# A change to a kernel

A Trainium2 kernel in raw Bass. Each change is traced through the code before it is run; then its result is given, and at the end why.

## The inputs

From the reference program:

~~~python
D_MODEL = 1024
BATCH = 1
SEQ = 128
DEPTH = 1
DEC_BATCH = 1
DEC_SEQ = 1024
PAST_LEN = 128
GRID_W = 64
CONV_WIDTH = D_MODEL // 2
MLSTM_HEADS = 4
MLSTM_DH = (D_MODEL // 2) // MLSTM_HEADS
MLSTM_W = MLSTM_HEADS * MLSTM_DH
MLSTM_CHUNK = 64
N_DIRS = 2
IN_COLS = 3 * CONV_WIDTH + 4 * MLSTM_W + 2 * N_DIRS * MLSTM_HEADS
PEER_HEADS = 8
PEER_DQ = 256
PEER_NKEYS = 128
PEER_N = PEER_NKEYS * PEER_NKEYS
PEER_TOPK = 16
PEER_BLOCK = 128
EPS = 1e-6
kernel_name = 'hymba_shortconv_bimlstm_peer_dit_step'
_drawn_inputs = setup_inputs
def setup_inputs(seed: int = 0) -> dict:
    key = jax.random.key(seed)
    ks = jax.random.split(key, 24)
    nrm = jax.random.normal
    D = D_MODEL
    f = jnp.float32
    return {
        'x_prompt': nrm(ks[0], (BATCH, SEQ, D), f),
        'x_sample': nrm(ks[1], (DEC_BATCH, DEC_SEQ, D), f),
        'state_C': 0.5 * nrm(ks[2], (DEC_BATCH, DEPTH, N_DIRS, MLSTM_HEADS, MLSTM_DH, MLSTM_DH), f),
        'state_n': 0.5 * nrm(ks[3], (DEC_BATCH, DEPTH, N_DIRS, MLSTM_HEADS, MLSTM_DH), f),
        'state_m': nrm(ks[4], (DEC_BATCH, DEPTH, N_DIRS, MLSTM_HEADS), f),
        'c': nrm(ks[5], (DEC_BATCH, D), f),
        'c_ctx': nrm(ks[6], (D,), f),
        'w_ada': 0.5 * D ** -0.5 * nrm(ks[7], (DEPTH, D, 6 * D), f),
        'b_ada': 0.01 * nrm(ks[8], (DEPTH, 6 * D), f),
        'g_norm1': 1.0 + 0.01 * nrm(ks[9], (DEPTH, D), f),
        'w_in': D ** -0.5 * nrm(ks[10], (DEPTH, D, IN_COLS), f),
        'b_igate': 0.1 * nrm(ks[11], (DEPTH, N_DIRS, MLSTM_HEADS), f),
        'b_fgate': 3.0 + 0.1 * nrm(ks[12], (DEPTH, N_DIRS, MLSTM_HEADS), f),
        'conv_w': 3.0 ** -0.5 * nrm(ks[13], (DEPTH, 3, CONV_WIDTH), f),
        'conv_b': 0.01 * nrm(ks[14], (DEPTH, CONV_WIDTH), f),
        'g_mlstm': 1.0 + 0.01 * nrm(ks[15], (DEPTH, MLSTM_HEADS, MLSTM_DH), f),
        'w_out': D ** -0.5 * nrm(ks[16], (DEPTH, D, D), f),
        'g_norm2': 1.0 + 0.01 * nrm(ks[17], (DEPTH, D), f),
        'peer_wq': D ** -0.5 * nrm(ks[18], (DEPTH, D, PEER_HEADS * PEER_DQ), f),
        'peer_k1': (PEER_DQ // 2) ** -0.5 * nrm(ks[19], (DEPTH, PEER_NKEYS, PEER_DQ // 2), f),
        'peer_k2': (PEER_DQ // 2) ** -0.5 * nrm(ks[20], (DEPTH, PEER_NKEYS, PEER_DQ // 2), f),
        'peer_u': D ** -0.5 * nrm(ks[21], (DEPTH, PEER_N, D), f),
        'peer_v': 0.3 * nrm(ks[22], (DEPTH, PEER_N, D), f),
        'g_final': 1.0 + 0.01 * nrm(ks[23], (D,), f),
    }
def setup_inputs(seed=0):
    import zlib
    import numpy as np
    out = dict(_drawn_inputs(seed))
    spreads = {}
    factors = {'state_C': 33.956,
     'state_n': 51.495,
     'state_m': 22.08,
     'g_norm1': 2.841,
     'conv_b': 44.738,
     'g_mlstm': 64.0,
     'g_norm2': 60.64,
     'g_final': 32.042}
    for name, (base, spread) in spreads.items():
        noise = np.random.default_rng([zlib.crc32(name.encode()), seed]).standard_normal(out[name].shape)
        drawn = base * np.exp(spread * noise) if base else spread * noise
        out[name] = __import__('jax').numpy.asarray(drawn.astype(out[name].dtype))
    for name, factor in factors.items():
        out[name] = (out[name] * factor).astype(out[name].dtype)
    return out
~~~

## The kernel

This version passes the check below. Parts that the changes do not touch are left out, as marked.

~~~python
from contextlib import ExitStack
import concourse.bass as bass
from concourse import mybir
ALU = mybir.AluOpType
ACT = mybir.ActivationFunctionType
F32 = mybir.dt.float32
U32 = mybir.dt.uint32
X = mybir.AxisListType.X
P = 128
D = 1024
KC = D // P
NT = 9
TOK = NT * P
BANK = 512
HEADS = 4
DH = 128
GRID = 64
PH = 8
TOPK = 16
KEYS = 128
EPS = 1e-6
LOW = -1.0e30
DROPPED = -3.0e38
# ... lines 24 to 29 stand in the diff
        nc.scalar.copy(spot[:, 0:1], t["ident"][:, 0:1])
    elif engine == "pool":
        return nc.gpsimd.tensor_tensor(spot[:, 1:2], t["ident"][:, 0:1], t["ident"][:, 0:1], ALU.add)
    else:
        nc.vector.memset(spot[:, 2:3], 0.0)
def modulation_stage(nc, ctx, t, ident, hT, room, gates, g_in, started):
    PIECES, SLOTS = 12, 4
    FIRST = 2 * D // BANK
    FULL, MODS = 2, 3
    ROWS = 3 * 32 + 2
    HALF = KC // 2
    with ExitStack() as own:
        def sb(name, shape):
            return own.enter_context(nc.sbuf_tensor(name, shape, F32))
        def psum(name, shape):
            return own.enter_context(nc.psum_tensor(name, shape, F32))
        def sem(name):
            return ctx.enter_context(nc.semaphore(name))
# ... lines 48 to 50 left out
        xt, square, st = sb("xt", [P, NT, D]), sb("square", [P, D]), sb("st", [P, NT, 4])
        g1, gain, shift = sb("g1", [P, KC]), sb("gain", [P, KC, 2]), sb("shift", [P, KC, 2])
        diag = sb("rstd_diag", [P, NT, P])
        ps_mod, ps_col = [psum(f"ps_mod{j}", [P, BANK]) for j in range(MODS)], psum("ps_col", [P, FIRST, P])
# ... lines 55 to 57 left out
        x_in = t["x_in"] = [sem(f"x_in{i}") for i in range(NT)]
# ... lines 59 to 67 left out
        with nc.Block() as block:
            @block.sync
            def _(sp):
# ... lines 71 to 88 left out
                for i in range(2, NT):
# ... lines 90 to 100 left out
            def _(pool):
# ... lines 102 to 104 left out
                nc.gpsimd.affine_select(out=ident[:], in_=ident[:], compare_op=ALU.is_equal, fill=0.0,
                                        base=0, pattern=[[-1, P]], channel_multiplier=1).then_inc(started, 1)
            @block.scalar
            def _(act):
# ... lines 109 to 123 left out
                for i in range(NT):
                    evict_low(i)
                    if i + 3 < NT:
                        root(i + 3)
            @block.tensor
            def _(pe):
# ... lines 130 to 160 left out
                for i in range(FULL, NT):
                    turn(i)
                    multiply(i + FIRST - FULL)
                for j in range(NT + FIRST - FULL, PIECES):
                    multiply(j)
            @block.vector
            def _(dve):
# ... lines 168 to 203 left out
                for j in range(2):
                    ks = slice(4 * j, 4 * j + 4)
                    column = ps_col[:, j, :].rearrange("p (q r) -> p q r", r=32)[:, :, 0:2]
                    nc.vector.tensor_copy(shift[:, ks], column)
                for j in range(2):
                    ks = slice(4 * j, 4 * j + 4)
                    column = ps_col[:, 2 + j, :].rearrange("p (q r) -> p q r", r=32)[:, :, 0:2]
                    nc.vector.scalar_tensor_tensor(out=gain[:, ks], in0=column, scalar=1.0,
                                                   in1=g1[:, ks].unsqueeze(2).to_broadcast([P, 4, 2]),
                                                   op0=ALU.add, op1=ALU.mult)
                dve.drain()
                nc.vector.memset(t["carry"][:, 2:3], 0.0).then_inc(gain_ready, 1)
                for i in range(NT):
                    evict_high(i)
                    if i + 3 < NT:
                        scale(i + 3)
                    if i:
                        bias(i + 3)
def mod_vector(t, cond, v):
    return t["mod"][cond, v * D:(v + 1) * D].partition_broadcast(P)
def context_stage(nc, ctx, t, ident, hT, gates, s, room, cx, og0, cg0):
    W = DH + 1
    HD = HEADS * DH
    NL = NT - 1
# ... lines 228 to 234 stand in the diff
        def sb(name, shape, dt=F32):
            return own.enter_context(nc.sbuf_tensor(name, shape, dt))
        def psum(name, shape):
            return own.enter_context(nc.psum_tensor(name, shape, F32))
        def sem(name):
            return ctx.enter_context(nc.semaphore(name))
        slab = room[:, 0:11 * TOK]
        def gate_row(n):
            return slab[0:HEADS, n * TOK:(n + 1) * TOK]
        gi, gf, lg = [gate_row(0), gate_row(1)], [gate_row(2), gate_row(3)], [gate_row(4), gate_row(5)]
        bsum, gmb, keep, low = gate_row(6), [gate_row(7), gate_row(8)], gate_row(9), gate_row(10)
        em, top = gi, lg[0]
        wo = slab[:, 0:KC * D].rearrange("p (k n) -> p k n", k=KC)
# ... lines 248 to 253 stand in the diff
        seen = vT[:].rearrange("p (d h n) -> p d h n", d=2, h=HEADS)
        kw = kT[:].rearrange("p (d h n) -> p d h n", d=2, h=HEADS)
        h2T = sb("ctx_h2T", [P, KC, P])
        cat = h2T[:]
        new, tmp = sb("new", [P, 2, HEADS, W]), sb("ctx_tmp", [P, HEADS, P])
        ends, newm = sb("ends", [HEADS, 3, NT]), sb("newm", [HEADS, 2])
        den, st = sb("ctx_den", [P, 2, HEADS]), sb("ctx_st", [P, 4])
        qs, sc = sb("ctx_qs", [P, 2, 2, P]), sb("ctx_sc", [P, 2, KEYS])
        keys = sb("ctx_keys", [P, 2, KEYS])
        val, ind = sb("ctx_val", [P, 2, TOPK]), sb("ctx_ind", [P, 2, TOPK], U32)
        work = sb("ctx_work", [P, 2 * TOPK * TOPK])
        cand, cand2 = work[:, 0:TOPK * TOPK], work[:, TOPK * TOPK:]
        sc2 = work[:, TOPK * TOPK:].rearrange("p (s k) -> p s k", s=2)
        onehot = work[:].rearrange("p (k j) -> p k j", j=TOPK)
        best, pos = sb("ctx_best", [P, TOPK]), sb("ctx_pos", [P, TOPK], U32)
        where, picked = sb("ctx_where", [P, 2, TOPK], U32), sb("ctx_picked", [P, 2, TOPK])
        iota, neg_best = sb("ctx_iota", [P, TOPK]), sb("ctx_neg_best", [P, 1])
        ex, z, expert = s["cex"], s["cz"], s["cexpert"]
        four = psum("ctx_four", [P, 4, BANK])
        gp = four[:].rearrange("p b n -> p (b n)")[:, 0:3 * BANK]
        ps_cols = four[:, 3]
        pp = [psum(f"ctx_pp{j}", [P, 2 * BANK]) for j in range(2)]
        def heads(b):
            return four[:, b].rearrange("p (h n) -> p h n", h=HEADS)
# ... lines 278 to 283 left out
        g_proj, g_forget, g_log, g_args = sem("g_proj"), sem("g_forget"), sem("g_log"), sem("g_args")
# ... lines 285 to 287 left out
        spread, argued, exped = sem("c_spread"), sem("c_argued"), sem("c_exped")
# ... lines 289 to 300 left out
        with nc.Block() as block:
            @block.sync
            def _(sp):
# ... lines 304 to 313 left out
                sp.wait_ge(g_args, 2)
                sp.dma_start(t["new_m"], newm[:]).then_inc(state_out, 16)
                sp.wait_ge(g_turned, 1)
                for a in range(2):
                    sp.dma_start(wo[:, :, a * BANK:(a + 1) * BANK],
                                 t["w_out"][:, :, a * BANK:(a + 1) * BANK]).then_inc(wo_in, 16)
# ... lines 320 to 327 left out
                sp.wait_ge(mixed, 1)
                for h in range(PH):
                    if h >= 4:
                        sp.wait_ge(q_done, h - 3)
                    sp.dma_start(wq[:, h % 4], t["wq"][:, :, h * 2 * P:(h + 1) * 2 * P]).then_inc(wq_in[h % 4], 16)
                    if h == 3:
                        sp.wait_ge(normed, 1)
                        sp.dma_start(t["x1c"], x1).then_inc(state_out, 16)
                sp.wait_ge(state_out, 16 * 12)
            @block.gpsimd
            def _(pool):
                nc.gpsimd.memset(select[:], 1.0)
                nc.gpsimd.memset(vtok[:, :, DH:W], 1.0)
                nc.gpsimd.memset(masks[:], 1.0)
                nc.gpsimd.iota(iota[:], pattern=[[1, TOPK]], base=0, channel_multiplier=0,
                               allow_small_or_imprecise_dtypes=True)
                pool.drain()
                nc.gpsimd.affine_select(out=masks[:, 0], in_=masks[:, 0], compare_op=ALU.is_ge, fill=0.0,
# ... lines 346 to 353 stand in the diff
                pool.wait_ge(chosen, 1)
                for k in range(cx["early"]):
                    nc.gpsimd.indirect_dma_start(
                        out=cx["ring"][k], out_offset=None, in_=t["uv_rows"],
                        in_offset=bass.IndirectOffsetOnAxis(ap=expert[:, 0, k:k + 1], axis=0),
                    ).then_inc(cx["rows_in"][k], 16)
            @block.tensor
            def _(pe):
                pe.wait_ge(t["g_in"], 48)
                for a, b in SPANS:
                    for k in range(KC):
                        last = nc.tensor.matmul(gp[:, a:b], wg[:, k, :], hT[:, k, a:b], start=(k == 0),
                                                stop=(k == KC - 1))
                last.then_inc(g_proj, 1)
                for n in range(HEADS):
                    if n >= 2:
                        pe.wait_ge(head_taken, n - 1)
                    for kind in range(KINDS):
# ... lines 372 to 376 left out
                def sides():
                    pe.wait_ge(gp_taken, 1)
                    pe.wait_ge(head_taken, HEADS)
                    for b, kind in ((0, K), (1, V)):
                        for h in range(HEADS):
                            last = nc.tensor.transpose(heads(b)[:, h], cp[:, kind, h], ident[:])
                        last.then_inc(sides_done, 1)
                    for h in range(HEADS):
                        last = nc.tensor.matmul(heads(2)[:, h], cp[:, K, h], cp[:, Q, h], start=True, stop=True)
                    last.then_inc(sides_done, 1)
                def project_half(n, kind, half):
                    if n >= 2:
                        pe.wait_ge(first_taken, n - 1)
                    a, b = half * BANK, (half + 1) * BANK
# ... lines 391 to 405 left out
                def numerators(d):
                    pe.wait_ge(ready, d + 1)
                    pe.wait_ge(num_taken, d + 1)
                    for h in range(HEADS):
                        last = nc.tensor.matmul(wide(0)[:, h // 2, h % 2], seen[:, d, h], vtok[:, h], start=True,
                                                stop=True)
                    last.then_inc(num_done, 1)
                sides()
                project_first(0, Q)
                pe.wait_ge(g_exp, 2)
                for d in range(2):
                    for kind, src in enumerate((gmb, em)):
                        for c in range(NT):
                            at = ((d * 2 + kind) * NT + c) * HEADS
                            last = nc.tensor.transpose(ps_cols[:, at:at + HEADS], src[d][:, c * P:(c + 1) * P],
                                                       ident[0:HEADS, 0:HEADS])
                last.then_inc(g_turned, 1)
                pe.wait_ge(consts, 1)
# ... lines 424 to 430 stand in the diff
                outer(0)
                numerators(0)
                outer(1)
                numerators(1)
                project_half(1, V, 0)
                pe.wait_ge(h_ready, 1)
                pe.wait_ge(kv_taken, 2)
                for h in range(HEADS):
                    last = nc.tensor.transpose(heads(2)[:, h], hsum[:, h], ident[:])
                last.then_inc(h_turned, 1)
                pe.wait_ge(num_taken, 3)
                pe.wait_ge(cat_ready, 1)
                pe.wait_ge(wo_in, 32)
                for a in range(2):
                    for k in range(KC):
                        last = nc.tensor.matmul(four[:, a], cat[:, k, :], wo[:, k, a * BANK:(a + 1) * BANK],
                                                start=(k == 0), stop=(k == KC - 1))
                last.then_inc(mixed, 1)
# ... lines 449 to 470 left out
                                                keys[:, half, :], start=True, stop=True)
                    last.then_inc(s_done, 1)
                pe.wait_ge(mix_read, 1)
                pe.wait_ge(h2T_ready, 1)
                pe.wait_ge(small_in, 48)
                query(0)
                for h in range(PH):
                    if h + 1 < PH:
                        query(h + 1)
                    score(h)
                    if h == 2:
                        project_first(2, K)
                    if h == 4:
                        project_first(3, OG)
                    if h == 6:
                        project_first(4, CG)
            @block.scalar
# ... lines 488 to 494 stand in the diff
                    act.wait_ge(kind_used, (n + 1) * KINDS)
                    src = pp[n % 2][:, 0:KINDS * P].rearrange("p (i n) -> p i n", i=KINDS)
                    nc.scalar.copy(cp[:, 0:3, h, :], src[:, 0:3])
                    nc.scalar.activation(cp[:, Q, h, :], src[:, Q], ACT.Copy, scale=float(DH) ** -0.5)
                    nc.scalar.copy(cp[:, K:OG + 1, h, :], src[:, K:OG + 1]).then_inc(head_taken, 1)
                act.wait_ge(g_forget, 1)
                for func, scale, bias in ((ACT.Abs, 1.0, 0.0), (ACT.Exp, -1.0, 0.0), (ACT.Ln, 1.0, 1.0)):
                    for d in range(2):
                        nc.scalar.activation(lg[d], gf[d] if func == ACT.Abs else lg[d], func, scale=scale, bias=bias)
                    act.drain()
                nc.scalar.copy(t["carry"][:, 0:1], ident[:, 0:1]).then_inc(g_log, 1)
                take_head(0)
                take_head(1)
                gate_exps(0)
                gate_exps(1)
                take_head(2)
                take_head(3)
                for b, out in ((0, ktok), (1, vtok[:, :, 0:DH]), (2, sT)):
                    act.wait_ge(sides_done, b + 1)
                    nc.scalar.copy(out, heads(b)).then_inc(sides_taken, 1)
# ... lines 515 to 517 left out
                by_kind = ps_cols[:, 0:16 * NT].rearrange("p (a b n) -> p a b n", a=2, b=2)
                flat_cols = cols[:].rearrange("p a b c h -> p a b (c h)")
                nc.scalar.activation(flat_cols[:, :, 0], by_kind[:, :, 0], ACT.Copy, scale=-1.0)
                nc.scalar.copy(flat_cols[:, :, 1], by_kind[:, :, 1]).then_inc(cols_ready, 1)
                for d in range(2):
                    act.wait_ge(argued, d + 1)
                    nc.scalar.activation(seen[:, d], seen[:, d], ACT.Exp).then_inc(exped, 1)
# ... lines 525 to 547 left out
                def soften(h):
                    act.wait_ge(chosen, h + 1)
                    nc.scalar.activation(ex[:, h], best[:], ACT.Exp, bias=neg_best[:],
                                         accum_out=z[:, h:h + 1]).then_inc(softened, 1)
                take_query(0)
                for h in range(PH):
# ... lines 554 to 556 left out
                    if h == 0:
                        act.wait_ge(first_done, 4)
                        nc.scalar.copy(vT[:], pp[1][:]).then_inc(first_taken, 1)
# ... lines 560 to 572 left out
            def _(dve):
# ... lines 574 to 577 left out
                nc.vector.memset(chunks(keep)[:, :, 0:1], 0.0)
                nc.vector.memset(chunks(low)[:, :, 0:1], LOW)
                dve.wait_ge(t["g_in"], 48)
                dve.wait_ge(g_proj, 1)
                for n, out in ((2, gf[0]), (3, gf[1]), (0, gi[0]), (1, gi[1])):
                    at = 32 * n
                    last = nc.vector.tensor_scalar(out, gp[at:at + HEADS, 0:TOK], gb[at:at + HEADS, :], None, ALU.add)
# ... lines 585 to 589 left out
                for d in range(2):
                    nc.vector.scalar_tensor_tensor(out=gf[d], in0=gf[d], scalar=0.0, in1=lg[d], op0=ALU.min,
                                                   op1=ALU.subtract)
                dve.drain()
                for d in range(2):
                    run = (lambda a: a) if d == 0 else (lambda a: a[:, ::-1])
                    end = P - 1 if d == 0 else 0
                    nc.vector.tensor_tensor_scan(out=run(bsum), data0=keep, data1=run(gf[d]), initial=0.0,
                                                 op0=ALU.mult, op1=ALU.add)
                    dve.drain()
                    nc.vector.tensor_tensor(gmb[d], gi[d], bsum, ALU.subtract)
                    dve.drain()
                    nc.vector.tensor_tensor_scan(out=run(top), data0=low, data1=run(gmb[d]), initial=0.0,
                                                 op0=ALU.add, op1=ALU.max)
                    dve.drain()
                    nc.vector.memset(ends[:, 2, 0:1], 0.0)
                    nc.vector.tensor_copy(ends[:, 0], chunks(top)[:, :, end])
                    nc.vector.tensor_copy(ends[:, 1], chunks(bsum)[:, :, end])
                    first = 1 if d == 0 else NT - 1
                    nc.vector.tensor_copy(ends[:, 2, first:first + 1], m0[:, d:d + 1])
                    dve.drain()
                    nc.vector.scalar_tensor_tensor(out=newm[:, d:d + 1], in0=ends[:, 0, 0:1], scalar=0.0,
                                                   in1=ends[:, 1, 0:1], op0=ALU.max, op1=ALU.add)
                    src = slice(1, NT - 1) if d == 0 else slice(NT - 1, 1, -1)
                    dst = slice(2, NT) if d == 0 else slice(NT - 2, 0, -1)
                    nc.vector.tensor_tensor_scan(out=ends[:, 2, dst], data0=ends[:, 0, src], data1=ends[:, 1, src],
                                                 initial=m0[:, d:d + 1], op0=ALU.max, op1=ALU.add)
                    dve.drain()
# ... lines 618 to 627 stand in the diff
                tap = lambda j: conv[:, :, j:j + 1]
                wide_tap = lambda j, n: tap(j).to_broadcast([P, HEADS, n])
                u, y = cp[:, XG], cp[:, CG]
                nc.vector.tensor_tensor(u, cp[:, CG], cp[:, XG], ALU.mult)
                dve.drain()
                nc.vector.tensor_tensor(y, u, wide_tap(1, P), ALU.mult)
                dve.drain()
                nc.vector.tensor_tensor(y, y, wide_tap(3, P), ALU.add)
                for j, to, frm in ((0, slice(1, None), slice(0, -1)), (2, slice(0, -1), slice(1, None))):
                    nc.vector.tensor_tensor(tmp[:, :, 0:P - 1], u[:, :, frm], wide_tap(j, P - 1), ALU.mult)
                    dve.drain()
                    nc.vector.tensor_tensor(y[:, :, to], y[:, :, to], tmp[:, :, 0:P - 1], ALU.add)
                    dve.drain()
                nc.vector.tensor_tensor(cat[:, 0:HEADS], cp[:, BG], y, ALU.mult)
                dve.wait_ge(consts, 1)
                dve.wait_ge(cols_ready, 1)
                for d in range(2):
                    dve.wait_ge(spread, d + 1)
                    for h in range(HEADS):
                        last = nc.vector.tensor_scalar(seen[:, d, h], heads(d)[:, h], cols[:, d, 0, 0, h:h + 1], 0.0,
                                                       ALU.subtract, ALU.min)
# ... lines 649 to 652 left out
                for d in range(2):
# ... lines 654 to 658 left out
                    nc.vector.tensor_tensor(seen[:, d], seen[:, d],
                                            masks[:, d, :].unsqueeze(1).to_broadcast([P, HEADS, P]), ALU.mult)
                    dve.drain()
                    nc.vector.tensor_tensor(seen[:, d], seen[:, d], sT, ALU.mult).then_inc(ready, 1)
                for d in range(2):
# ... lines 664 to 671 left out
                    nc.vector.tensor_tensor(den[:, 0, :], den[:, 0, :], cols[:, d, 1, 0, :], ALU.max)
# ... lines 673 to 693 left out
                nc.vector.tensor_tensor(tmp[:], heads(2), gm[:].unsqueeze(2).to_broadcast([P, HEADS, P]), ALU.mult)
# ... lines 695 to 716 left out
                for h in range(PH):
# ... lines 718 to 755 left out
                    nc.vector.tensor_tensor(onehot, iota[:].unsqueeze(1).to_broadcast([P, 2 * TOPK, TOPK]),
                                            flat.unsqueeze(2).to_broadcast([P, 2 * TOPK, TOPK]), ALU.is_equal)
# ... lines 758 to 767 left out
                    hs = slice(h * TOPK, (h + 1) * TOPK)
# ... lines 769 to 772 left out
BODY = ["ktok", "og", "vtok", "s", "u0", "a0", "cg", "kv0", "xg", "num0", "k", "a1", "u1", "bg", "kv1", "q",
# ... lines 774 to 780 left out
def jobs_until(h, name):
    at = (h, BODY.index(name))
    return [(g, x) for g, x in JOBS if (g, BODY.index(x)) <= at]
def job_done(h, name):
    return len(jobs_until(h, name))
def evicted(h, name):
    r = region_of(name)
    return r, 1 + sum(region_of(x) == r for _, x in jobs_until(h, name))
def region_free(h, name):
    r, value = evicted(h, name)
    return r, value - ((h, name) in JOBS)
def mixer_stage(nc, ctx, t, ident, hT, s, cx, wo, gfin, wo_in):
    W = DH + 1
    NL = NT - 1
    BESIDE = ((12, 3, 3, 6, 15, 5, 0, 13, 1), (22, 7, 4, 6, 14, 4, 0, 12, 1), (21, 6, 5, 6, 15, 4, 0, 13, 1),
              (20, 6, 8, 1, 11, 5, 0, 5, 1))
    MASK_AFTER = (12, 22, 22, 22)
    GELU_HEAD = 2
    with ExitStack() as own:
        def sb(name, shape):
            return own.enter_context(nc.sbuf_tensor(name, shape, F32))
# ... lines 802 to 808 stand in the diff
        ktok, sT, qa, kw, hsum = (by_tile(a) for a in cx["spare"][2:7])
        vtok = sb("vtok", [P, NL, W])
        sT_back = sb("sT_back", [P, NL, P])
        seen = sb("seen", [P, NL, P])
        states = sb("states", [P, NL, W])
        num = sb("num", [P, NL, P])
        y = sb("y", [P, NL * P])
        dec = sb("dec", [P, NL])
        den = sb("den", [P, 2, NL])
        mixed = sb("mixed_rows", [P, 2, NL * P])
        dot, gelu, wt, rz = sb("c_dot", [P, PH * TOPK]), sb("c_gelu", [P, PH * TOPK]), cx["wt"], sb("c_rz", [P, PH])
        acc = cx["acc"]
        region = [cx["banks"][:, 3 * r * BANK:3 * (r + 1) * BANK] for r in range(2)]
        mix0 = region[1][:, 0:2 * BANK]
        cat0 = s["cat0"]
        cat0_ready, vec0_in, gfin_in = t["started"], t["x_in"][0], t["x_in"][2]
        w_in = s["w_in"]
        RS = cx["slots"]
# ... lines 827 to 841 left out
        def reg(name):
            return region[region_of(name)]
        def toks(name):
            return reg(name)[:, 0:NL * P]
        def tiles(name):
            return reg(name)[:, 0:NL * P].rearrange("p (c n) -> p c n", c=NL)
        def wide(name):
            return reg(name)[:].rearrange("p (b n) -> p b n", b=3)[:, :, 0:3 * W].rearrange(
                "p b (c n) -> p b c n", c=3)
        def wide_at(name, c):
            return reg(name)[:, (c // 3) * BANK + (c % 3) * W:(c // 3) * BANK + (c % 3 + 1) * W]
        with nc.Block() as block:
            @block.sync
            def _(sp):
# ... lines 856 to 864 left out
                for h in range(HEADS):
                    for name in BODY:
# ... lines 867 to 870 left out
                        if name == "bg" and h == HEADS - 1:
                            sp.wait_ge(jobs_done, job_done(h, "bg"))
                            for a in range(2):
                                sp.dma_start(wo[:, :, a * BANK:(a + 1) * BANK],
                                             t["w_out"][:, :, a * BANK:(a + 1) * BANK]).then_inc(wo_in[a], 16)
# ... lines 876 to 892 left out
            def _(pool):
# ... lines 894 to 900 left out
                for k in range(cx["early"], cx["begun"]):
                    if k in mask_at:
                        wait_evicted(pool, mask_at.index(k), "s")
                        nc.gpsimd.affine_select(out=sT_back[:], in_=sT, compare_op=ALU.is_ge, fill=0.0, base=0,
                                                pattern=[[0, NL], [-1, P]], channel_multiplier=1)
                        pool.drain()
                        nc.gpsimd.affine_select(out=sT, in_=sT, compare_op=ALU.is_ge, fill=0.0, base=0,
                                                pattern=[[0, NL], [1, P]], channel_multiplier=-1).then_inc(masked, 1)
# ... lines 909 to 916 left out
            def _(pe):
                def project(name, head, free_at):
                    pe.wait_ge(w_in[PROJ[name]], 16 * (HEADS + head))
                    pe.wait_ge(free[free_at[0]], free_at[1])
                    for k in range(KC):
                        for a, b in ((0, BANK), (BANK, NL * P)):
                            last = nc.tensor.matmul(reg(name)[:, a:b], w[:, PROJ[name], k, :], hT[:, k, P + a:P + b],
                                                    start=(k == 0), stop=(k == KC - 1))
                    last.then_inc(jobs_done, 1)
                def mix_first(a, ks):
                    for k in ks:
                        nc.tensor.matmul(mix0[:, a * BANK:(a + 1) * BANK], cat0[:, k, :],
                                         wo[:, k, a * BANK:(a + 1) * BANK], start=(k == 0),
                                         stop=(k == 2 * HEADS - 1))
                def body(h):
# ... lines 932 to 934 left out
                    def project_own(name):
                        project(name, h, region_free(h, name))
                    def project_next(name):
                        if h < HEADS - 1:
                            project(name, h + 1, region_free(h, name))
                    def turn(name, src):
                        for c in range(NL):
                            last = nc.tensor.transpose(tiles(name)[:, c], src[:, c * P:(c + 1) * P], ident[:])
                        last.then_inc(jobs_done, 1)
                    take("ktok")
                    turn("ktok", kT)
                    if h:
                        project_own("og")
                    take("vtok")
                    turn("vtok", vT)
                    take("s")
                    for c in range(NL):
# ... lines 952 to 962 stand in the diff
                        take(f"kv{d}")
                        for c in range(NL):
                            last = nc.tensor.matmul(wide_at(f"kv{d}", c), kw[:, c, :], vtok[:, c, :],
                                                    start=True, stop=True)
                        last.then_inc(jobs_done, 1)
                    def numerators(d):
                        pe.wait_ge(ready, h * 2 + (d + 1))
                        wait_evicted(pe, h, "vtok")
                        wait_evicted(pe, h, f"kv{d}")
                        take(f"num{d}")
                        for c in range(NL):
                            last = nc.tensor.matmul(wide_at(f"num{d}", c), seen[:, c, :], vtok[:, c, :],
                                                    start=True, stop=False)
# ... lines 976 to 991 stand in the diff
                    numerators(1)
                    project_next("v")
                    known = range(2 * HEADS - 1)
                    if h == HEADS - 1:
                        wait_evicted(pe, h, "bg")
                        pe.wait_ge(wo_in[0], 16)
                        mix_first(0, known)
                    pe.wait_ge(h_ready, h + 1)
                    take("hT")
                    for c in range(NL):
                        last = nc.tensor.transpose(tiles("hT")[:, c], hsum[:, c, :], ident[:])
                    last.then_inc(jobs_done, 1)
                    if h < HEADS - 1:
                        for name in HANDED_ON:
                            wait_evicted(pe, h, name)
                    else:
                        pe.wait_ge(wo_in[1], 16)
# ... lines 1009 to 1016 left out
            def _(act):
                EVICT = {"q": (qT, float(DH) ** -0.5), "k": (kT, 1.0), "v": (vT, 1.0)}
                def body(h):
                    def evict(name, out, src, func=ACT.Copy, scale=1.0):
                        act.wait_ge(jobs_done, job_done(h, name))
                        nc.scalar.activation(out, src, func, scale=scale).then_inc(free[region_of(name)], 1)
# ... lines 1023 to 1033 left out
                    def exps(d):
                        act.wait_ge(jobs_done, job_done(h, f"u{d}"))
                        for c in range(NL):
                            last = nc.scalar.activation(seen[:, c, :], tiles(f"u{d}")[:, c], ACT.Relu, scale=-1.0,
                                                        bias=cols[:, d, 0, c + 1, h:h + 1])
                        last.then_inc(free[region_of(f"u{d}")], 1)
                        act.drain()
                        nc.scalar.activation(seen[:], seen[:], ACT.Exp, scale=-1.0)
# ... lines 1042 to 1081 left out
            def _(dve):
# ... lines 1083 to 1085 left out
                def context(until):
                    for k in range(done[0], until):
# ... lines 1088 to 1097 left out
                        row = ring[k % RS]
                        if k < PICKS:
                            nc.vector.tensor_tensor_reduce(out=row, in0=row, in1=s["ch2"][:], scale=1.0, scalar=0.0,
                                                           op0=ALU.mult, op1=ALU.add,
                                                           accum_out=dot[:, k:k + 1]).then_inc(c_read, 1)
                        else:
                            nc.vector.scalar_tensor_tensor(out=acc[:], in0=row, scalar=wt[:, k - PICKS:k - PICKS + 1],
# ... lines 1105 to 1109 left out
                def body(h):
# ... lines 1111 to 1131 left out
                    def combine(d):
# ... lines 1133 to 1140 left out
                        nc.vector.tensor_tensor(den[:, 0, :], den[:, 0, :], cols[:, d, 1, 1:, h], ALU.max)
# ... lines 1142 to 1156 left out
                    for tap, (to, frm) in ((0, (slice(1, None), slice(0, -1))), (2, (slice(0, -1), slice(1, None)))):
# ... lines 1158 to 1203 left out
def peer_stage(nc, ctx, t, ident, room, cx, wo, gfin, wo_in):
    NL = NT - 1
    RING = 8
    DIAG = 2
    UNIT = TOPK
# ... lines 1209 to 1216 left out
    with ExitStack() as own:
# ... lines 1218 to 1252 left out
        acc = [banks[:, 0:2 * BANK], cx["acc"]]
        ps_q, ps_s = (banks[:, b * BANK:b * BANK + 2 * P].rearrange("p (s n) -> p s n", s=2) for b in (2, 5))
        mix = banks[:, 3 * BANK:5 * BANK]
# ... lines 1256 to 1270 left out
        U_T = PH * UNIT
        G_T = PH * GROUPS
        with nc.Block() as block:
            @block.sync
            def _(sp):
# ... lines 1276 to 1299 left out
                sp.wait_ge(y_out, 16 * NT)
            @block.gpsimd
            def _(pool):
                nc.gpsimd.iota(iota[:], pattern=[[1, TOPK]], base=0, channel_multiplier=0,
# ... lines 1304 to 1310 left out
                for i in range(NL):
                    for h in range(PH):
                        pool.wait_ge(chosen, i * PH + h + 1)
                        for k in range(UNIT):
                            row = i * U_T + h * UNIT + k
                            if row == 2:
                                pool.wait_ge(c_read, 2 * PICKS)
                            if row == 6:
                                pool.wait_ge(gained, 1)
                            if row >= RING:
                                pool.wait_ge(summed, row - RING + 1)
# ... lines 1322 to 1326 left out
            def _(pe):
# ... lines 1328 to 1343 left out
                def mix_quarter(n, quarter):
                    a, part = divmod(quarter, 2)
# ... lines 1346 to 1348 left out
                    for k in range(part * KC // 2, (part + 1) * KC // 2):
                        last = nc.tensor.matmul(mix[:, a * BANK:(a + 1) * BANK], cat[:, k, :],
                                                wo[:, k, a * BANK:(a + 1) * BANK], start=(k == 0),
                                                stop=(k == KC - 1))
                    if part:
# ... lines 1354 to 1365 left out
                for i in range(NL):
                    for h in range(PH):
# ... lines 1368 to 1372 left out
                        for k in range(UNIT):
                            row = i * U_T + h * UNIT + k
                            pe.wait_ge(rows_in[k % RING], 16 * (row // RING + 1))
                            pe.wait_ge(diagonal, row + 1)
                            for a in range(2):
                                last = nc.tensor.matmul(acc[i % 2][:, a * BANK:(a + 1) * BANK], diag[:, k % DIAG, :],
                                                        uv[:, k % RING, D + a * BANK:D + (a + 1) * BANK],
# ... lines 1380 to 1390 left out
            def _(act):
# ... lines 1392 to 1399 left out
                def soften(i, h):
                    act.wait_ge(chosen, i * PH + (h + 1))
                    nc.scalar.activation(ex[:, h % 2], best[:], ACT.Exp, bias=low[:],
# ... lines 1403 to 1417 left out
                for i in range(NL):
                    for h in range(PH):
                        following = h + 1 < PH or i + 1 < NL
                        for g in range(GROUPS):
                            ks = slice(g * GROUP, (g + 1) * GROUP)
# ... lines 1423 to 1425 left out
                            for k in range(g * GROUP, (g + 1) * GROUP):
                                row = i * U_T + h * UNIT + k
                                if row >= DIAG:
                                    act.wait_ge(summed, row - DIAG + 1)
# ... lines 1430 to 1447 left out
            def _(dve):
# ... lines 1449 to 1482 left out
                def choose_experts(i, h):
# ... lines 1484 to 1488 left out
                    nc.vector.tensor_tensor(onehot, iota[:].unsqueeze(1).to_broadcast([P, 2 * TOPK, TOPK]),
                                            flat.unsqueeze(2).to_broadcast([P, 2 * TOPK, TOPK]), ALU.is_equal)
# ... lines 1491 to 1499 left out
                def weigh(i, h, g):
                    ks = slice(g * GROUP, (g + 1) * GROUP)
# ... lines 1502 to 1530 left out
                def context(first, until):
                    for k in range(first, until):
# ... lines 1533 to 1576 left out
                for i in range(NL):
                    nc.vector.tensor_copy(h2[:], next_h[:]).then_inc(copied, 1)
                    dve.drain()
                    for h in range(PH):
                        following = h + 1 < PH or i + 1 < NL
                        for g in range(GROUPS):
                            for k in range(g * GROUP, (g + 1) * GROUP):
                                row = i * U_T + h * UNIT + k
                                dve.wait_ge(rows_in[k % RING], 16 * (row // RING + 1))
# ... lines 1586 to 1609 left out
def build(nc, t):
    with ExitStack() as ctx:
# ... lines 1612 to 1617 left out
        place = sb("hT_then_w_out", [P, KC * TOK])
        hT = place[:].rearrange("p (k n) -> p k n", k=KC)
        wo = place[:, 0:KC * D].rearrange("p (k n) -> p k n", k=KC)
        gfin = place[:, KC * D:(KC + 1) * D]
        wo_in = [ctx.enter_context(nc.semaphore(f"wo_in{a}")) for a in range(2)]
        NL = NT - 1
        t["g_in"] = ctx.enter_context(nc.semaphore("g_in"))
        with ExitStack() as early:
            def shared(name, shape, dt=F32):
                return early.enter_context(nc.sbuf_tensor(name, shape, dt))
            room = shared("room", [P, 16 * D])[:]
            rows = room.rearrange("p (r n) -> p r n", n=D)
            cx = {"ring": [rows[:, r] for r in (8, 9, 13, 14, 4, 5, 6, 7)], "slots": 8, "early": 4, "spare": [rows[:, r] for r in (0, 1, 2, 3, 10, 11, 12)],
                 "g2": rows[:, 12], "v_expert": rows[:, 15, 0:P].bitcast(U32),
                 "wt": rows[:, 15, P:2 * P],
                 "gate1": rows[:, 1], "gain": rows[:, 2], "shift": rows[:, 3], "g2_first": rows[:, 10],
                 "rows_in": [ctx.enter_context(nc.semaphore(f"c_rows_in{j}")) for j in range(8)],
                 "read": ctx.enter_context(nc.semaphore("c_read"))}
            with ExitStack() as both:
                gates = [both.enter_context(nc.sbuf_tensor(name, shape, F32))
                         for name, shape in (("wg", [P, KC, P]), ("gb", [P, 1]), ("m0", [HEADS, 2]))]
# ... lines 1639 to 1646 stand in the diff
                s["cat0"] = gates[0]
                s["cexpert"] = both.enter_context(nc.sbuf_tensor("cexpert", [P, 2, PH * TOPK], U32))
                context_stage(nc, ctx, t, ident, hT, gates, s, room, cx, *cx["spare"][0:2])
                cx["acc"] = early.enter_context(nc.psum_tensor("acc", [P, D], F32))
                cx["banks"] = early.enter_context(nc.psum_tensor("banks", [P, 6 * BANK], F32))[:]
                mixer_stage(nc, ctx, t, ident, hT, s, cx, wo, gfin, wo_in)
            peer_stage(nc, ctx, t, ident, room, cx, wo, gfin, wo_in)
def layouts(i):
    import numpy as np
    a = {k: np.asarray(v) for k, v in i.items()}
    w_in = a["w_in"][0]
    def spread(g):
        wide = np.zeros(g.shape[:-1] + (32,), g.dtype)
        wide[..., :HEADS] = g
        return wide.reshape(g.shape[:-2] + (P,))
    out = {
        "x": np.concatenate([a["x_prompt"].reshape(1, P, D), a["x_sample"].reshape(NT - 1, P, D)]),
        "cond": np.stack([a["c_ctx"], a["c"][0]]).reshape(2, KC, P).transpose(2, 1, 0),
# ... lines 1665 to 1668 left out
        "w_gate": spread(w_in[:, 3584:].reshape(KC, P, 4, HEADS)).transpose(1, 0, 2),
        "b_gate": spread(np.stack([a["b_igate"][0], a["b_fgate"][0]]).reshape(4, HEADS))[:, None],
# ... lines 1671 to 1680 left out
OUTS = {"y": (NT, P, D), "new_C": (2, HEADS, DH, DH), "new_n": (2, HEADS, DH, 1), "new_m": (HEADS, 2)}
SCRATCH = {"mod": (2, 6 * D), "cat": (NT - 1, P, 2 * HEADS, P), "x1c": (P, D)}
def kernel(**inputs):
# ... lines 1684 to 1694 left out
    return (y[0].reshape(1, P, D), y[1:].reshape(1, (NT - 1) * P, D),
            r["out_new_C"].reshape(1, 1, 2, HEADS, DH, DH), r["out_new_n"].reshape(1, 1, 2, HEADS, DH),
            r["out_new_m"].T.reshape(1, 1, 2, HEADS))
~~~

## The check

Each version is built for the chip and then run in the instruction-level simulator with its race detector on. The run must end, and the outputs must be finite and agree with the reference within bounds. A version can fail by a data race, a semaphore race, a deadlock, NaN or inf, wrong values, a read of memory that it has not written, or a refusal by the build. The simulator fills memory that was never written with NaN and refuses most reads of bytes that still belong to an earlier tile. The race detector takes semaphore waits and drains, with what follows from them, as order. Queue order serves between TensorE's matmuls and transposes, except in the row-tile case below; on another engine it does not order a compute instruction's write after an earlier compute instruction's read, whatever the distance. It also counts as data races, when nothing orders them, two engines on one PSUM bank and 32-partition quadrant, reads included; two matmuls from different row tiles of one tiling mode into one bank and quadrant; and two Pool instructions in which different Q7 cores both read or both write the same 16 partitions, the cores being counted from each operand's start partition. A wait on an engine's compute instruction covers its earlier compute instructions. Most reads of SBUF or PSUM bytes last written under another tensor's name are refused, padding included.

## Change 1, to the kernel above

~~~diff
--- before.py
+++ after.py
@@ -24,6 +24,9 @@
 KINDS = 7
 CG, XG, BG, Q, K, V, OG = range(KINDS)
 SPANS = [(0, 512), (512, 1024), (1024, TOK)]
+NEG_U_PARTS = ((0, 0, P + BANK), (32, P + BANK, TOK))
+DECAY_PARTS = ((64, 0, P + BANK), (96, P + BANK, TOK))
+TIME_ROWS = (0, 32, 64, 96)
 def carry_wait(nc, t, engine):
     spot = t["carry"]
     if engine == "act":
@@ -228,7 +231,7 @@
     ORDER = (3, 2, 1, 0)
     wg, gb, m0 = gates
     w, qT, kT, vT = s["w"], s["qT"], s["kT"], s["vT"]
-    neg_u, decay, cols, masks, select = s["neg_u"], s["decay"], s["cols"], s["masks"], s["select"]
+    times, cols, masks, select = s["times"], s["cols"], s["masks"], s["select"]
     conv, gm = s["conv"], s["gm"]
     h2 = s["ch2"]
     with ExitStack() as own:
@@ -248,6 +251,7 @@
         x1, gate1, gain, shift = (slab[:, (KC + j) * D:(KC + j + 1) * D] for j in range(4))
         wq = slab[:, 0:KC * D].rearrange("p (s k n) -> p s k n", s=4, k=KC)
         chunks = lambda a: a.rearrange("h (c n) -> h c n", c=NT)
+        chunks_of = lambda a: a.rearrange("h (c n) -> h c n", n=P)
         cp = room[:, 11 * TOK:11 * TOK + KINDS * HD].rearrange("p (i h n) -> p i h n", i=KINDS, h=HEADS)
         ktok, sT, hsum = (sb(n, [P, HEADS, P])[:] for n in ("ctx_ktok", "ctx_sT", "ctx_hsum"))
         vtok = sb("ctx_vtok", [P, HEADS, W])[:]
@@ -346,8 +350,10 @@
                                         base=0, pattern=[[1, P]], channel_multiplier=-1)
                 nc.gpsimd.affine_select(out=masks[:, 1], in_=masks[:, 1], compare_op=ALU.is_ge, fill=0.0,
                                         base=0, pattern=[[-1, P]], channel_multiplier=1)
-                nc.gpsimd.affine_select(out=select[:], in_=select[:], compare_op=ALU.is_equal, fill=0.0,
-                                        base=0, pattern=[[-1, HEADS], [0, P]], channel_multiplier=1)
+                for at in TIME_ROWS:
+                    nc.gpsimd.affine_select(out=select[at:at + HEADS], in_=select[at:at + HEADS],
+                                            compare_op=ALU.is_equal, fill=0.0, base=0,
+                                            pattern=[[-1, HEADS], [0, P]], channel_multiplier=1)
                 pool.drain()
                 nc.gpsimd.memset(t["junk"][:, 0:1], 1.0).then_inc(consts, 1)
                 pool.wait_ge(state_out, 16 * 12)
@@ -424,7 +430,8 @@
                 for d in range(2):
                     pe.wait_ge(sides_taken, d + 1)
                     for h in range(HEADS):
-                        last = nc.tensor.matmul(heads(d)[:, h], select[:, h], neg_u[:, d, 0:P], start=True, stop=True)
+                        last = nc.tensor.matmul(heads(d)[:, h], select[0:HEADS, h], times[0:HEADS, d, 0:P],
+                                                start=True, stop=True)
                     last.then_inc(spread, 1)
                 pe.wait_ge(sides_taken, 3)
                 pe.wait_ge(cols_ready, 1)
@@ -488,7 +495,9 @@
             def _(act):
                 def gate_exps(d):
                     act.wait_ge(g_args, d + 1)
-                    nc.scalar.activation(decay[:, d], decay[:, d], ACT.Exp)
+                    for at, a, b in DECAY_PARTS:
+                        row = times[at:at + HEADS, d, 0:b - a]
+                        nc.scalar.activation(row, row, ACT.Exp)
                     nc.scalar.activation(em[d], em[d], ACT.Exp).then_inc(g_exp, 1)
                 def take_head(n):
                     h = ORDER[n]
@@ -618,10 +627,14 @@
                     before = ends[:, 2, :].unsqueeze(2).to_broadcast([HEADS, NT, P])
                     nc.vector.tensor_tensor(chunks(top), chunks(top), before, ALU.max)
                     dve.drain()
-                    nc.vector.tensor_scalar(neg_u[:, d], top, -1.0, None, ALU.mult)
-                    nc.vector.tensor_tensor(chunks(decay[:, d]), before, chunks(top), ALU.subtract)
-                    dve.drain()
-                    nc.vector.tensor_tensor(em[d], neg_u[:, d], bsum, ALU.subtract).then_inc(g_args, 1)
+                    for at, a, b in NEG_U_PARTS:
+                        nc.vector.tensor_scalar(times[at:at + HEADS, d, 0:b - a], top[:, a:b], -1.0, None, ALU.mult)
+                    for at, a, b in DECAY_PARTS:
+                        part = slice(a // P, b // P)
+                        nc.vector.tensor_tensor(chunks_of(times[at:at + HEADS, d, 0:b - a]), before[:, part],
+                                                chunks(top)[:, part], ALU.subtract)
+                    nc.vector.scalar_tensor_tensor(out=em[d], in0=top, scalar=-1.0, in1=bsum, op0=ALU.mult,
+                                                   op1=ALU.subtract).then_inc(g_args, 1)
                     dve.drain()
                 dve.wait_ge(small_in, 48)
                 dve.wait_ge(head_taken, HEADS)
@@ -802,7 +815,7 @@
         def sem(name):
             return ctx.enter_context(nc.semaphore(name))
         w, qT, kT, vT = s["w"], s["qT"], s["kT"], s["vT"]
-        neg_u, decay, cols, masks, select = s["neg_u"], s["decay"], s["cols"], s["masks"], s["select"]
+        times, cols, masks, select = s["times"], s["cols"], s["masks"], s["select"]
         conv, gm, ring = s["conv"], s["gm"], cx["ring"]
         by_tile = lambda a: a.rearrange("p (c n) -> p c n", c=NL)
         og, u = cx["spare"][0], cx["spare"][1]
@@ -952,11 +965,12 @@
                         last = nc.tensor.matmul(tiles("s")[:, c], kT[:, c * P:(c + 1) * P], qT[:, c * P:(c + 1) * P],
                                                 start=True, stop=True)
                     last.then_inc(jobs_done, 1)
-                    def spread(src, name, d):
+                    def spread(parts, name, d):
                         take(f"{name}{d}")
-                        for a, b in ((0, BANK), (BANK, NL * P)):
-                            last = nc.tensor.matmul(reg(f"{name}{d}")[:, a:b], select[:, h], src[:, d, P + a:P + b],
-                                                    start=True, stop=True)
+                        for at, a, b in parts:
+                            first = max(a, P)
+                            last = nc.tensor.matmul(reg(f"{name}{d}")[:, first - P:b - P], select[at:at + HEADS, h],
+                                                    times[at:at + HEADS, d, first - a:b - a], start=True, stop=True)
                         last.then_inc(jobs_done, 1)
                     def outer(d):
                         pe.wait_ge(weighted, h * 2 + (d + 1))
@@ -976,16 +990,16 @@
                             last = nc.tensor.matmul(wide_at(f"num{d}", c), qa[:, c, :], states[:, c, :],
                                                     start=False, stop=True)
                         last.then_inc(jobs_done, 1)
-                    spread(neg_u, "u", 0)
-                    spread(decay, "a", 0)
+                    spread(NEG_U_PARTS, "u", 0)
+                    spread(DECAY_PARTS, "a", 0)
                     if h:
                         project_own("cg")
                     outer(0)
                     project_own("xg")
                     numerators(0)
                     project_next("k")
-                    spread(decay, "a", 1)
-                    spread(neg_u, "u", 1)
+                    spread(DECAY_PARTS, "a", 1)
+                    spread(NEG_U_PARTS, "u", 1)
                     project_own("bg")
                     outer(1)
                     project_next("q")
@@ -1639,8 +1653,8 @@
                 modulation_stage(nc, ctx, t, ident, hT, room, gates, t["g_in"], started)
                 s = {"w_in": [ctx.enter_context(nc.semaphore(f"w_in{k}")) for k in range(KINDS)]}
                 for name, shape in (("w", [P, KINDS, KC, P]), ("qT", [P, NL * P]), ("kT", [P, NL * P]),
-                                    ("vT", [P, NL * P]), ("neg_u", [HEADS, 2, TOK]), ("decay", [HEADS, 2, TOK]),
-                                    ("cols", [P, 2, 2, NT, HEADS]), ("masks", [P, 2, P]), ("select", [HEADS, HEADS, P]),
+                                    ("vT", [P, NL * P]), ("times", [P, 2, P + BANK]),
+                                    ("cols", [P, 2, 2, NT, HEADS]), ("masks", [P, 2, P]), ("select", [P, HEADS, P]),
                                     ("conv", [P, HEADS, 4]), ("gm", [P, HEADS]), ("ch2", [P, D]),
                                     ("cex", [P, PH, TOPK]), ("cz", [P, PH])):
                     s[name] = both.enter_context(nc.sbuf_tensor(name, shape, F32))
~~~

### Trace

1. The hunks, in order.
- Constants: `NEG_U_PARTS` (0, 0, 640), (32, 640, 1152); `DECAY_PARTS` (64, 0, 640), (96, 640, 1152); `TIME_ROWS`.
- `context_stage`: `neg_u` and `decay` become `times`; a helper `chunks_of` is added.
- Pool: one `affine_select` on `select` becomes four, at partitions 0, 32, 64, 96.
- PE, context: the spread matmul reads `select[0:4, h]` and `times[0:4, d, 0:128]`.
- ACT `gate_exps`: two Exp on `times` rows 64 and 96.
- DVE: four writes into `times`; `em[d]` comes from `top` and `bsum`; one drain is removed.
- Mixer: rename; `spread` issues one matmul per part, from different start partitions, into `reg(...)`.
- `build`: `times` is [128, 2, 640]; `select` is [128, 4, 128].

2. SBUF. Before, `neg_u` and `decay` took 2 × 2 × 1152 × 4 = 18432 bytes per partition. Now `times` takes 2 × 640 × 4 = 5120. `select` stays at 2048 bytes per partition. The total shrinks.

3. Pool instructions on `select`. The Trainium skill, GPSIMD Engine Reference, states that core k serves partitions 16k to 16k+15 and that consecutive Pool instructions are no barrier between cores. The check counts cores from each operand's start partition.
- `memset(select[:], 1.0)` writes all 128 partitions with cores 0 to 7. `pool.drain()` follows before any select.
- The four selects touch partitions 0-3, 32-35, 64-67 and 96-99, each with core 0 by the check's count. These are four distinct groups of 16 partitions, so no two of them share a group.
- Between the drain and the next drain stand the two `masks` selects, which start at partition 0 and cover 128 partitions: core 2 reads and writes partitions 32-47, core 4 partitions 64-79, core 6 partitions 96-111.
- Does the select at 32 conflict with them? It reads and writes partitions 32-35 with core 0, while core 2 reads and writes the group 32-47 in the `masks[:, 1]` select. No drain or wait lies between `masks[:, 1]` and the loop.
- The rule as worded is "two Pool instructions in which different Q7 cores both read or both write the same 16 partitions". It names reads with reads and does not ask for the same bytes or the same tensor. The pair meets it, for `at` = 32, 64 and 96.
- The earlier version's select began at partition 0, where core 0 agrees with the `masks` selects, so this pair is new.

4. Values of `select`. The predicate is `channel_multiplier` × channel − h == 0 with `base=0`. It gives the identity on rows `at..at+3` only if the channel counts from the operand's start partition. The Trainium skill does not say how `affine_select` counts. This stays open and would show only as late wrong values.

5. DVE writes, d = 0 and d = 1.
- `times[0:4, d, 0:640]` from `top[:, 0:640]`; `times[32:36, d, 0:512]` from `top[:, 640:1152]`.
- Decay: `part` = 0:5 gives [4, 5, 128] into `times[64:68, d, 0:640]`; `part` = 5:9 gives [4, 4, 128] into `times[96:100, d, 0:512]`. Shapes agree.
- Both SBUF inputs, `before` and `top`, start at partition 0; only the output moves quadrant.
- Does the removed drain matter? It ordered the read of `neg_u` after its write. `em[d]` now reads `top` and `bsum`; `top` was drained after the `max`. `em[d]` is `gi[d]`, last read by the `gmb` subtraction several drains earlier. The value (−top) − bsum is unchanged.
- `g_args` sits on the last DVE instruction and covers the four writes. The closing `dve.drain()` remains before `bsum` and `top` are rewritten.

6. ACT. After `act.wait_ge(g_args, d + 1)` the two Exp work on 640 and 512 columns, exactly the written ranges, on disjoint partitions. DVE meanwhile writes the other d, different columns. `g_exp` still rises once per d.

7. PE, context. `pe.wait_ge(g_exp, 2)` covers `times`, and `pe.wait_ge(consts, 1)` covers `select`. Both operands start at partition 0 with K = 4, as before. Nothing changes in banks.

8. PE, mixer `spread`, by hand.
- Part (0, 0, 640): `first` = 128, output 0:512, reads `times[0:4, d, 128:640]`, tokens 128-639. This is the region's first bank.
- Part (32, 640, 1152): `first` = 640, output 512:1024, reads `times[32:36, d, 0:512]`, tokens 640-1151. This is the second bank.
- Decay is the same from rows 64 and 96. All columns read were written. `lhsT` and `rhs` share the start partition, one of 0/32/64/96, as the Trainium skill, TensorE: Matmul & The Clock Gate, requires of a tile position.
- Within one `spread` the two row tiles write different banks, so they do not collide.

9. Across `spread` calls. `u` writes from row tiles 0 and 32, `a` from 64 and 96, each over two banks and all four quadrants. They collide only if they share a region with no wait between them. In `BODY`, "u0", "a0" and "a1", "u1" are adjacent. `region_of` and `take` are left out. If two of them share a region, a `take` on `free` would order them through the eviction; the printed lines do not settle it. Neighbours such as `project_own("cg")` use K = 128, another tiling mode, so the row-tile rule does not name them, though plain queue order is promised only "except across row tiles".

10. Weighing. Space, shapes, index ranges and semaphore counts all close. No operand is shown to be illegal. The one finding on printed lines is step 3: the selects at partitions 32, 64 and 96 run with core 0 beside the `masks` selects, which serve those groups with cores 2, 4 and 6, and no drain separates them. It arises at the start of `context_stage` on every schedule, ahead of the open points in steps 4 and 9. The doubt is whether the rule reaches across different tensors; its wording speaks only of partitions. The forecast is a data race between Pool instructions.

Verdict before the run: it fails with a data race (chance of passing: 35 in 100).

### Result

The version failed with a data race.

~~~text
RaceCondition: Serialization hazard (Pool instruction with Q7 core 2 reading SBUF partitions 32-47 then Pool instruction with Q7 core 0 reading SBUF partitions 32-47): the earlier instruction is Pool instruction #15 and engine Pool is only synchronized with Pool instructions through #13 when the current instruction issues; two Q7 cores both reading, or both writing, the same 16 SBUF partitions at the same time can corrupt data and hang the Pool engine (seen on trn2 hardware). Make the Pool engine wait for the earlier instruction's completion before it issues the current one.
Earlier instruction:
I-956 :  PL TensorScalarAffineSelect out=[dt.float32@masks_set+128:[[256, 128], [1, 128]]] in=[R[Pool_zero], dt.float32@masks_set+128:[[256, 128], [1, 128]]] base=0 pattern=[[-1, 128]] channel_multiplier=1 compare_op=AluOpType.is_ge fill_value=nan 
Current instruction:
I-958 :  PL TensorScalarAffineSelect out=[dt.float32@select_set+16384:[[512, 4], [1, 512]]] in=[R[Pool_zero], dt.float32@select_set+16384:[[512, 4], [1, 512]]] base=0 pattern=[[-1, 4], [0, 128]] channel_multiplier=1 compare_op=AluOpType.is_equal fill_value=nan 
~~~

## Trying a fix

Step 3 found this fault: instruction #15 (I-956) is the `masks[:, 1]` select, whose core 2 reads partitions 32-47; I-958 is the `at` = 32 select, element offset 16384 = 32 × 512, on core 0. A drain before the loop orders all four.

~~~diff
--- before.py
+++ after.py
@@ -351,4 +351,5 @@
                 nc.gpsimd.affine_select(out=masks[:, 1], in_=masks[:, 1], compare_op=ALU.is_ge, fill=0.0,
                                         base=0, pattern=[[-1, P]], channel_multiplier=1)
+                pool.drain()
                 for at in TIME_ROWS:
                     nc.gpsimd.affine_select(out=select[at:at + HEADS], in_=select[at:at + HEADS],
~~~

The added drain finishes both `masks` selects before any `select` row group starts, and the four row groups share no 16 partitions. No semaphore count or space total changes, and the existing drain still precedes `consts`. The remaining risks were hidden so far: whether `affine_select` counts channels from the operand's start, and how the row tiles in `spread` order against each other. Both look likely to hold, since eviction waits should separate reuse of a region. Chance of passing: 82 in 100.

The patched version passed the check.

The pass bears out the cause in the simulator; the patched version was not run on a chip. The patch cures the fault and keeps the whole change. It gives up the overlap of the `masks` selects with the `select` ones, including `at` = 0, which needed no wait. The forecast's "eviction waits should separate reuse of a region" rests on the left-out `region_of` and `take`; the run reports no race there but does not show which wait orders it.

## Why change 1 failed

The deciding rule comes from the message and the check's description: two Pool instructions in which different Q7 cores both read, or both write, the same 16 partitions need a drain or a wait between them, whatever the tensors. Before the change the `select` operand began at partition 0, like the `masks` operands, so the same core served each shared group.

On trn2 the hazard has been seen to corrupt data and hang the Pool engine, as the message says.

The trace in hindsight. Step 3 decided it, and it holds. The doubt of step 10 is settled: the rule reaches across tensors, `masks` against `select`. Step 4 left the counting of `affine_select` open; the patched version keeps `base=0` and passes, so in the simulator the channel counts from the operand's start partition. Step 9 rested on the left-out `region_of` and `take`; the patched version keeps `spread` unchanged and the detector reports nothing there.

To carry over. When a change adds a Pool compute instruction, moves the start partition of its operand, or removes a drain or a wait, count the cores from each operand's start partition. Compare the instruction with every other Pool compute instruction, earlier or later, on any tensor, that no drain or wait on completion separates from it. Where two different cores both read, or both write, one group of 16 partitions, a drain or a wait must stand between the two instructions.
